# A change to a kernel

A Trainium2 kernel in raw Bass. Each change is traced through the code before it is run; then its result is given, and at the end why.

## The inputs

From the reference program:

~~~python
D_MODEL = 2048
BATCH = 1
SEQ = 512
DEPTH = 2
DEC_BATCH = 8
DEC_SEQ = 4
PAST_LEN = 512
PAGE_SIZE = 128
F32 = jnp.float32
GROUP_W = D_MODEL // 4
RET_HEADS = 4
RET_DV = GROUP_W // RET_HEADS
RET_DK = RET_DV // 2
RET_CHUNK = 128
SB_HEADS = 4
SB_HD = GROUP_W // SB_HEADS
SB_BLOCK = 128
DSA_HEADS = 4
DSA_HD = GROUP_W // DSA_HEADS
IDX_HEADS = 8
IDX_HD = 64
DSA_TOPK_MAX = 256
DSA_BLOCK = 128
DSA_CACHE_W = 2 * DSA_HD + IDX_HD
RW_HD = 64
RW_HEADS = GROUP_W // RW_HD
RW_DECAY_LORA = 96
RW_A_LORA = 96
SHIFT_W = 3 * GROUP_W + RW_DECAY_LORA + RW_A_LORA
RW_LN_EPS = 64e-5
NORM_EPS = 1e-6
ROPE_BASE = 10000.0
IN_COLS = sum(n for _, n in COL_SIZES)
kernel_name = 'hybrid_ret_sb_dsa_rwkv7_step'
_drawn_inputs = setup_inputs
def setup_inputs(seed: int = 0) -> dict:
    key = jax.random.key(seed)
    ks = jax.random.split(key, 24)
    n_pages = PAST_LEN // PAGE_SIZE
    n_used = DEC_BATCH * n_pages
    n_pool = n_used + max(1, n_used // 4)
    nrm = lambda k, s, sc: sc * jax.random.normal(k, s, F32)
    x_prompt = nrm(ks[0], (BATCH, SEQ, D_MODEL), 1.0)
    x_sample = nrm(ks[1], (DEC_BATCH, DEC_SEQ, D_MODEL), 1.0)
    cache_sb_kv = nrm(ks[2], (DEPTH, n_pool, PAGE_SIZE, 2, SB_HEADS, SB_HD), 1.0)
    cache_dsa = nrm(ks[3], (DEPTH, n_pool, PAGE_SIZE, DSA_CACHE_W), 1.0)
    state_ret = nrm(ks[4], (DEPTH, DEC_BATCH, RET_HEADS, RET_DK, RET_DV), 0.5)
    state_wkv = nrm(ks[5], (DEPTH, DEC_BATCH, RW_HEADS, RW_HD, RW_HD), 0.3)
    state_shift = nrm(ks[6], (DEPTH, DEC_BATCH, SHIFT_W), 1.0)
    page_table = jax.random.permutation(ks[7], n_pool)[:n_used].reshape(DEC_BATCH, n_pages).astype(jnp.int32)
    norm_g = 1.0 + nrm(ks[8], (DEPTH, D_MODEL), 0.02)
    w_in = nrm(ks[9], (DEPTH, D_MODEL, IN_COLS), D_MODEL ** -0.5)
    shift_mu = jax.random.uniform(ks[10], (DEPTH, SHIFT_W), F32)
    rw_w0 = jax.random.uniform(ks[11], (DEPTH, GROUP_W), F32, -3.0, 0.0)
    rw_w2 = nrm(ks[12], (DEPTH, RW_DECAY_LORA, GROUP_W), 0.5 * RW_DECAY_LORA ** -0.5)
    rw_a0 = nrm(ks[13], (DEPTH, GROUP_W), 0.1)
    rw_a2 = nrm(ks[14], (DEPTH, RW_A_LORA, GROUP_W), 0.5 * RW_A_LORA ** -0.5)
    rw_kk = 0.85 + nrm(ks[15], (DEPTH, GROUP_W), 0.05)
    rw_ka = 1.0 + nrm(ks[16], (DEPTH, GROUP_W), 0.05)
    rw_rk = nrm(ks[17], (DEPTH, RW_HEADS, RW_HD), 0.1)
    rw_lnx_w = 1.0 + nrm(ks[18], (DEPTH, GROUP_W), 0.02)
    rw_lnx_b = nrm(ks[19], (DEPTH, GROUP_W), 0.01)
    w_out = nrm(ks[20], (DEPTH, D_MODEL, D_MODEL), D_MODEL ** -0.5)
    final_g = 1.0 + nrm(ks[21], (D_MODEL,), 0.02)
    return {'x_prompt': x_prompt, 'x_sample': x_sample, 'cache_sb_kv': cache_sb_kv, 'cache_dsa': cache_dsa,
            'state_ret': state_ret, 'state_wkv': state_wkv, 'state_shift': state_shift, 'page_table': page_table,
            'norm_g': norm_g, 'w_in': w_in, 'shift_mu': shift_mu, 'rw_w0': rw_w0, 'rw_w2': rw_w2,
            'rw_a0': rw_a0, 'rw_a2': rw_a2, 'rw_kk': rw_kk, 'rw_ka': rw_ka, 'rw_rk': rw_rk,
            'rw_lnx_w': rw_lnx_w, 'rw_lnx_b': rw_lnx_b, 'w_out': w_out, 'final_g': final_g}
def setup_inputs(seed=0):
    import zlib
    import numpy as np
    out = dict(_drawn_inputs(seed))
    spreads = {}
    factors = {'rw_kk': 3.144, 'rw_lnx_w': 6.727, 'rw_lnx_b': 24.228, 'final_g': 7.618}
    for name, (base, spread) in spreads.items():
        noise = np.random.default_rng([zlib.crc32(name.encode()), seed]).standard_normal(out[name].shape)
        drawn = base * np.exp(spread * noise) if base else spread * noise
        out[name] = jnp.asarray(drawn.astype(out[name].dtype))
    for name, factor in factors.items():
        out[name] = (out[name] * factor).astype(out[name].dtype)
    return out
~~~

## The kernel

This version passes the check below. Parts that the changes do not touch are left out, as marked.

~~~python
from contextlib import ExitStack, contextmanager
import numpy as np
import concourse.bass as bass
from concourse import mybir
F32 = mybir.dt.float32
F32R = mybir.dt.float32r
I32 = mybir.dt.int32
ALU = mybir.AluOpType
ACT = mybir.ActivationFunctionType
AX = mybir.AxisListType
P = 128
D = 2048
KT = D // P
DEPTH = 2
NP = 512
NB = 8
DS = 4
NS = NB * DS
NT = NP + NS
QB = NP // P
# ... lines 21 to 24 left out
GW = 512
DSA_W = 320
SHIFT_W = 1728
LORA = 96
TOPK = 128
TOPK_S = (PAST + DS) // 4
C = 64
NC = NP // C
H8 = 8
# ... lines 34 to 46 left out
PRM_ROWS = ROW_MU + 14
def constants():
    f = np.float32
    at, parts = {}, []
    def add(name, a):
        a = np.asarray(a, f).reshape(len(a), -1)
        full = np.zeros((P, a.shape[1]), f)
        full[: len(a)] = a
        at[name] = (sum(x.shape[1] for x in parts), a.shape[1])
# ... lines 56 to 65 left out
    same = t[:, None] // DS == t[None] // DS
    dt = t[None] - t[:, None]
    add("ret_mask_s", np.stack([np.where(same & (dt >= 0), np.exp(np.maximum(dt, 0) * g), 0) for g in LOG_G], 1))
    qdec = np.zeros((P, 2, 4)); kdec = np.zeros((P, 2, 4))
    qdec[:, 0] = np.exp((i[:, None] + 1) * LOG_G); kdec[:, 0] = np.exp((P - 1 - i[:, None]) * LOG_G)
    qdec[:NS, 1] = np.exp((t[:, None] % DS + 1) * LOG_G); kdec[:NS, 1] = np.exp((DS - 1 - t[:, None] % DS) * LOG_G)
    add("qdec", qdec); add("kdec", kdec)
    pos = np.zeros((P, TT), f)
    for a in range(QB):
        pos[:, a] = a * P + i
    pos[:NS, QB] = PAST + t % DS
    inv = (1.0 / (10000.0 ** (np.arange(32, dtype=f) / f(32)))).astype(f)
    ang = (pos[:, :, None] * inv).astype(f).astype(np.float64)
    add("cos", np.cos(ang)); add("sin", np.sin(ang))
    add("cosk", np.cos(ang) * 0.125); add("sink", np.sin(ang) * 0.125)
    add("seq_of", (t[:, None] // DS == np.arange(NB)[None]))
    add("before_s", same & (t[:, None] < t[None]))
    add("dsa_neg", np.where(i[None] <= i[:, None], 0, NEG))
    row = np.arange(P) % NS
# ... lines 85 to 94 stand in the diff
AT, TABLE = constants()
@contextmanager
def stage(nc, signals):
    with nc.Block() as block:
        yield block
    nc.gpsimd.sem_clear(range(signals[0].num, signals[-1].num + 1))
    nc.all_engine_barrier()
class Steps:
    def __init__(self, engine, sem):
        self.engine, self.sem, self.n = engine, sem, 0
    def __call__(self, instruction):
# ... lines 106 to 110 left out
    def then(self, instruction):
        self(instruction)
        self.wait()
class Loads:
    def __init__(self, engine, sem):
        self.engine, self.sem, self.n = engine, sem, 0
# ... lines 117 to 162 left out
def scope(nc, ctx):
    def sb(name, shape, dt=F32):
        return ctx.enter_context(nc.sbuf_tensor(name, shape, dt))
    def ps(name, shape):
        return ctx.enter_context(nc.psum_tensor(name, shape, F32))
    return sb, ps
def turn(nc, k, name, jobs):
    turned, kept_v, kept_s = k.signals[:3]
    R = 4
    with ExitStack() as ctx:
        _, ps = scope(nc, ctx)
        banks = ps(f"{name}_banks", [P, R, 512])
        with stage(nc, k.signals) as block:
            @block.tensor
            def _(pe):
                for n, (pieces, _) in enumerate(jobs):
# ... lines 179 to 182 left out
                    for piece in pieces:
                        rows, cols = piece.shape
                        last = pe.transpose(banks[0:cols, n % R, at:at + rows], piece, k.c("ident")[0:rows, 0:rows])
                        at += rows
                    last.then_inc(turned, 1)
            def copies(engine, copy, kept, odd):
                for n, (_, outs) in enumerate(jobs):
                    if n % 2 != odd:
                        continue
                    engine.wait_ge(turned, n + 1)
# ... lines 193 to 196 left out
            def _(dve):
                copies(dve, dve.tensor_copy, kept_v, 0)
            @block.scalar
            def _(act):
                copies(act, act.copy, kept_s, 1)
HALF_K = KT // 2
# ... lines 203 to 209 left out
def project(nc, k, l, name, weights, tiles, source, keep, gates=()):
# ... lines 211 to 215 left out
    with ExitStack() as ctx:
        _, ps = scope(nc, ctx)
        psum = ps(f"{name}_psum", [P, 2, 2, 512])
        with stage(nc, k.signals) as block:
            @block.sync
            def _(sp):
                for u in range(pieces):
                    col, width, twice = tiles[u // 2]
                    half = slice(HALF_K * (u % 2), HALF_K * (u % 2) + HALF_K)
                    if u >= 4:
                        sp.wait_ge(parted, u - 3)
                    dst = k.raw[:, u % 4, :, :]
# ... lines 228 to 314 left out
        sb, _ = scope(nc, ctx)
# ... lines 316 to 319 left out
            def _(act):
                for t in range(KT):
                    act.copy(hi[:, t, :], k.mixT[:, t, :]).then_inc(rounded, 1)
            @block.vector
            def _(dve):
                for t in range(KT):
                    dve.wait_ge(rounded, t + 1)
                    dve.tensor_tensor(lo[:, t, :], k.mixT[:, t, :], hi[:, t, :], ALU.subtract)
        weight_buffers(k, "out", sb)
        project(nc, k, l, "out", k.w_out, [(P * i, P, False) for i in range(KT)], (hi, lo), None)
def load_x(nc, k):
    with ExitStack() as ctx:
        sb, _ = scope(nc, ctx)
        rows = sb("x_rows", [P, 2, D])
        for a in range(TT):
            n = P if a < QB else NS
            arrived, = k.signals[:1]
            with stage(nc, k.signals) as block:
                @block.sync
                def _(sp):
                    src = k.x_prompt.rearrange("b t d -> (b t) d")[a * P:a * P + n] if a < QB else k.x_sample.rearrange("b t d -> (b t) d")
                    sp.dma_start(rows[0:n, a % 2, :], src).then_inc(arrived, 16)
                    sp.wait_ge(arrived, 16)
            turn(nc, k, f"xin{a}", [([rows[0:n, a % 2, P * (4 * q + i):P * (4 * q + i + 1)] for i in range(4)],
                 [(lambda b, n=n: b[:, 0:4 * n].rearrange("p (i t) -> p i t", t=n), k.xT[:, 4 * q:4 * q + 4, a * P:a * P + n])]) for q in range(4)])
def norm(nc, k, name, gains, out):
    squared, summed, scaled, powered, logged, normed, rounded, parted = k.signals[:8]
    with ExitStack() as ctx:
        sb, ps = scope(nc, ctx)
        sq = sb(f"{name}_sq", [P, 2, NT])
        rs = sb(f"{name}_rs", [P, NT])
# ... lines 351 to 365 left out
            def _(pe):
                for t in range(KT):
                    pe.wait_ge(squared, t + 1)
                    pe.matmul(sums[:, 0, :], k.c("ones"), sq[:, t % 2, 0:NP], start=(t == 0), stop=(t == KT - 1))
                    pe.matmul(sums[:, 1, 0:NS], k.c("ones"), sq[:, t % 2, NP:NT], start=(t == 0), stop=(t == KT - 1)).then_inc(summed, 1)
# ... lines 371 to 387 left out
        sb, _ = scope(nc, ctx)
        rows = sb("prm_rows", [PRM_ROWS, P])
        loaded, cleared = k.signals[:2]
        with stage(nc, k.signals) as block:
            @block.vector
            def _(dve):
                dve.memset(rows[:, :], 0.0).then_inc(cleared, 1)
# ... lines 395 to 398 left out
                def full(row, ap, n):
                    load(rows[row:row + n, :], ap[bass.ds(l, 1)].rearrange("a (n p) -> (a n) p", p=P))
# ... lines 401 to 413 left out
    moved, = k.signals[:1]
    with stage(nc, k.signals) as block:
        @block.sync
        def _(sp):
            a, b = k.x_spill.rearrange("p (k t) -> p k t", t=NT), k.xT[:, :, :]
            (sp.dma_start(b, a) if back else sp.dma_start(a, b)).then_inc(moved, 16)
            sp.wait_ge(moved, 16)
def store_y(nc, k):
    with ExitStack() as ctx:
        sb, _ = scope(nc, ctx)
        rows = sb("fg_rows", [KT, P])
# ... lines 425 to 427 left out
        moved, = k.signals[:1]
        with stage(nc, k.signals) as block:
            @block.sync
            def _(sp):
                sp.dma_start(rows[:, :], k.final_g.rearrange("(n p) -> n p", p=P)).then_inc(moved, 16)
                sp.wait_ge(moved, 16)
# ... lines 434 to 441 left out
                def _(sp):
                    dst = k.y_prompt.rearrange("b t d -> (b t) d")[a * P:a * P + n] if a < QB else k.y_sample.rearrange("b t d -> (b t) d")
                    sp.dma_start(dst, y[0:n, :]).then_inc(moved, 16)
                    sp.wait_ge(moved, 16)
# ... lines 446 to 448 left out
        def _(dve):
            for i in range(3):
                dve.tensor_tensor(k.mixT[:, first + i, :], k.mixT[:, first + i, :], k.ft[:, g + i, :], ALU.mult)
        @block.gpsimd
        def _(pool):
            pool.tensor_tensor(k.mixT[:, first + 3, :], k.mixT[:, first + 3, :], k.ft[:, g + 3, :], ALU.mult)
# ... lines 455 to 459 left out
    ft = k.ft
    with ExitStack() as ctx:
        sb, ps = scope(nc, ctx)
# ... lines 463 to 466 left out
        state = sb("ret_state", [P, 2, 2 * P])
# ... lines 468 to 476 left out
        turned, loaded = k.signals[:2]
# ... lines 478 to 529 left out
        scored, masked, made, kept, grown, carried, stored = k.signals[:7]
# ... lines 531 to 561 left out
                def _(act):
                    for c in range(QB):
                        act.wait_ge(made, c + 1)
                        act.copy(k.mixT[:, 0:4, c * P:c * P + P], p_out[:, c % 2, :].rearrange("p (h t) -> p h t", h=4)).then_inc(kept, 1)
# ... lines 566 to 588 left out
        scored, masked, made, grown, spread, advanced, copied, stored = k.signals[:8]
# ... lines 590 to 618 left out
                def _(act):
                    act.wait_ge(made, 1)
                    act.copy(k.mixT[:, 0:4, NP:NT], p_out[:, 0:4 * NS].rearrange("p (h t) -> p h t", h=4)).then_inc(copied, 1)
# ... lines 622 to 653 left out
    squared, summed, scaled, powered, normed, logged = k.signals[:6]
    with ExitStack() as ctx:
        _, ps = scope(nc, ctx)
# ... lines 657 to 669 left out
            def _(pe):
                for i in range(4):
                    pe.wait_ge(squared, i + 1)
                    pe.matmul(sums[:, i % 2, 0, :], k.c("ones"), k.scratch[:, i % 2, 0:NP], start=True, stop=True)
                    pe.matmul(sums[:, i % 2, 1, 0:NS], k.c("ones"), k.scratch[:, i % 2, NP:NT], start=True, stop=True).then_inc(summed, 1)
# ... lines 675 to 684 left out
    ft = k.ft
    with ExitStack() as ctx:
        sb, ps = scope(nc, ctx)
# ... lines 688 to 694 left out
        scored, split, shrunk, logged, summed_up, weighted, exped, applied, kept, stored, own, stepped = k.signals[:12]
# ... lines 696 to 698 left out
        def blk(t, h, b, lo=0, hi=None):
# ... lines 700 to 781 left out
                            last = pool.tensor_tensor(w, w, k.c("before"), ALU.mult)
# ... lines 783 to 802 left out
                                dve.tensor_tensor(g[:, 0:P], g[:, 0:P], k.c("before"), ALU.mult).then_inc(logged, 1)
# ... lines 804 to 811 left out
    ft = k.ft
# ... lines 813 to 815 left out
        sb, ps = scope(nc, ctx)
# ... lines 817 to 826 left out
        loaded, turned, copied_s, copied_v, scored = k.signals[0:2], *k.signals[2:6]
# ... lines 828 to 837 left out
            def _(sp):
                load_pages(sp, 0, turned, PAGES)
# ... lines 840 to 870 left out
            def _(dve):
                copies(dve, dve.tensor_copy, copied_v, 0)
            @block.scalar
            def _(act):
                copies(act, act.copy, copied_s, 1)
        scaled, shrunk, missed, summed, weighted, done = k.signals[:6]
        paged = lambda t: t[:, 0:4, :]
        new = lambda t: t[0:NS, 4, :]
        z = (p_z[:, 0, :].rearrange("p (g c) -> p g c", g=4), p_z[0:NS, 1, 0:COLS])
        both = (paged, new)
# ... lines 881 to 927 left out
            def _(sp):
                load_pages(sp, 1, applied, 1)
# ... lines 930 to 942 left out
            def _(act):
                act.wait_ge(applied, NB)
                act.copy(k.mixT[:, 4:8, NP:NT], p_out[:, 0:COLS].rearrange("p (h t) -> p h t", h=4))
def take_top(dve, step, rounds, top, score, work):
    for r in range(rounds):
        src = score if r == 0 else work
# ... lines 949 to 951 left out
    ft = k.ft
    with ExitStack() as ctx:
        sb, ps = scope(nc, ctx)
# ... lines 955 to 962 left out
        stored, cleared, weighed = k.signals[:3]
        with stage(nc, k.signals) as block:
            @block.sync
            def _(sp):
                store = Loads(sp, stored)
                store(k.p_dsa[bass.ds(l, 1), 0].rearrange("a (n p) w -> p (a n) w", p=P), tm[:, 0:QB, 0:DSA_W])
                store(k.s_dsa[bass.ds(l, 1)].rearrange("a n t w -> (a n t) w"), tm[0:NS, QB, 0:DSA_W])
                store.wait()
            @block.gpsimd
            def _(pool):
                pool.memset(ikz[64:128, 0, :], 0.0)
                pool.memset(ikz[0:64, 1, :], 0.0)
            @block.vector
            def _(dve):
                for r in range(2):
                    dve.tensor_copy(ikz[64 * r:64 * r + 64, r, :], ft[64 * r:64 * r + 64, 6, 0:NP])
                dve.tensor_scalar(tm[:, 0:QB, 320:328], tm[:, 0:QB, 320:328], 8 ** -0.5, None, ALU.mult)
                dve.tensor_scalar(tm[0:NS, QB, 320:328], tm[0:NS, QB, 320:328], 8 ** -0.5, None, ALU.mult)
# ... lines 981 to 984 left out
    ft = k.ft
    with ExitStack() as ctx:
        sb, ps = scope(nc, ctx)
# ... lines 988 to 990 left out
        top = sb("dsa_top", [P, 8])
# ... lines 992 to 999 left out
        multiplied, rectified, added, looked, biased, exped, normed, turned, copied, applied, kept, own = k.signals[:12]
# ... lines 1001 to 1099 left out
    ft = k.ft
# ... lines 1101 to 1103 left out
        sb, ps = scope(nc, ctx)
# ... lines 1105 to 1108 left out
        stored, loaded, own, zeroed = k.signals[:4]
# ... lines 1110 to 1119 left out
            def _(pool):
                pool.memset(iq[:, :, :, :, :], 0.0)
                pool.memset(qs[:, :, :, :], 0.0).then_inc(zeroed, 1)
# ... lines 1123 to 1131 left out
                dve.tensor_tensor(wx[:, :, :], k.c("spread")[0:NS].rearrange("p (s c) -> p s c", s=NB),
                                  wv[:, :].unsqueeze(2).to_broadcast([NS, NB, P]), ALU.mult)
# ... lines 1134 to 1246 left out
                def _(act):
                    act.wait_ge(biased, 1)
                    act.activation(logit[:, :], logit[:, :], ACT.Exp, bias=small[:, 0:1], accum_out=small[:, 1:2]).then_inc(exped, 1)
                    act.wait_ge(applied, NB)
                    act.copy(k.mixT[:, 8:12, NP:NT], p_out[:, 0:P].rearrange("p (h t) -> p h t", h=4))
# ... lines 1252 to 1266 left out
R_SLOT, WL_SLOT, K_SLOT, V_SLOT, AL_SLOT, RG_SLOT = 0, 4, 5, 9, 13, 14
# ... lines 1268 to 1271 left out
        sb, _ = scope(nc, ctx)
        k.bonus = sb("rw_bonus", [P, 4, NT])
        k.kr = sb("rw_kr", [P, 4, NC, 2, C])
        k.bk = sb("rw_bk", [P, 4, NC, 2, C])
        k.ends = sb("rw_ends", [P, 4, NC])
# ... lines 1277 to 1284 left out
def token_shift(nc, k, l):
    ft = k.ft
    with ExitStack() as ctx:
        sb, _ = scope(nc, ctx)
        rows = sb("ts_rows", [NB, SHIFT_W])
# ... lines 1290 to 1296 left out
            def _(sp):
                sp.dma_start(rows[:, :], k.state_shift[bass.ds(l, 1)].rearrange("a n w -> (a n) w")).then_inc(loaded, 16)
                sp.wait_ge(loaded, 16)
# ... lines 1300 to 1303 left out
        width = {s: (LORA if s in (WL_SLOT, AL_SLOT) else P) for s in range(14)}
        at = 0
# ... lines 1306 to 1313 left out
            def _(sp):
                store = Loads(sp, loaded)
                store(k.p_shift[bass.ds(l, 1)].rearrange("a n w -> (a n) w"), last_p[:, :])
                store(k.s_shift[bass.ds(l, 1)].rearrange("a n w -> (a n) w"), last_s[:, :])
                store.wait()
# ... lines 1319 to 1333 left out
def rwkv_vectors(nc, k, l, outer):
    ft = k.ft
    sb, _ = scope(nc, outer)
    logw = sb("rv_logw", [P, 4, NT])
    beta = sb("rv_beta", [P, 4, NT])
# ... lines 1339 to 1341 left out
    with ExitStack() as ctx:
        sb2, ps = scope(nc, ctx)
# ... lines 1344 to 1349 left out
            def _(sp):
                load = Loads(sp, loaded)
                load(lora[:, 0, :], k.rw_w2[bass.ds(l, 1)].rearrange("a r c -> (a r) c"))
                load(lora[:, 1, :], k.rw_a2[bass.ds(l, 1)].rearrange("a r c -> (a r) c"))
# ... lines 1354 to 1392 left out
        squared, summed, bounded, inverted, stepped, logged = k.signals[:6]
        with stage(nc, k.signals) as block:
            @block.vector
            def _(dve):
                step = Steps(dve, stepped)
                for i in range(4):
# ... lines 1399 to 1410 left out
                    dve.wait_ge(summed, 2 * i + 2)
# ... lines 1412 to 1415 left out
            def _(pe):
                for i in range(4):
                    for u in range(2):
# ... lines 1419 to 1423 left out
                        pe.matmul(prod[:, u, 1, 0:NS], k.c("head_ones"), tmp[:, u, NP:NT], start=True, stop=True).then_inc(summed, 1)
            @block.scalar
            def _(act):
                for i in range(4):
                    act.wait_ge(bounded, 2 * i + 2)
                    inverse_root(act, logged, tmp[:, 0, :], scale=KK_SCALE, at=i).then_inc(inverted, 1)
        lam = sb2("rv_lam", [P, 2, NP])
        exps = sb2("rv_exps", [P, 2, 3, NP])
        summed, shifted, exped, used, ended = k.signals[:5]
        with stage(nc, k.signals) as block:
            @block.vector
            def _(dve):
                for i in range(5):
                    if i < 4:
# ... lines 1438 to 1440 left out
                        dve.tensor_tensor_scan(lam[:, i % 2, :], k.c("chunk_in"), w, 0.0, ALU.mult, ALU.add).then_inc(summed, 1)
                        dve.wait_ge(summed, i + 1)
                        dve.tensor_tensor(tmp[:, i % 2, 0:NP], lam[:, i % 2, :], w, ALU.subtract).then_inc(shifted, 1)
                    if i >= 1:
# ... lines 1445 to 1452 left out
                        dve.tensor_copy(k.ends[:, j, :], up[:, :, C - 1]).then_inc(used, 1)
            @block.scalar
            def _(act):
                for i in range(4):
                    if i >= 2:
                        act.wait_ge(used, i - 1)
                    act.wait_ge(summed, i + 1)
# ... lines 1460 to 1465 left out
def rwkv_samples(nc, k, l):
    HALF = 32
    with ExitStack() as ctx:
        sb, _ = scope(nc, ctx)
        rows = sb("rs_rows", [NS, 6, GW])
# ... lines 1471 to 1473 left out
        state = sb("rs_state", [P, HALF, C])
# ... lines 1475 to 1477 left out
        other = sb("rs_other", [P, DS, HALF])
# ... lines 1479 to 1482 left out
        with stage(nc, k.signals) as block:
            @block.sync
            def _(sp):
                sp.dma_start(k.sample_rows, rows[:, :, :].rearrange("p v c -> p (v c)")).then_inc(stored, 16)
# ... lines 1487 to 1501 left out
            def _(dve):
# ... lines 1503 to 1509 left out
                for t in range(DS):
# ... lines 1511 to 1513 left out
                    step.then(dve.tensor_tensor(Z, sa[:, :].unsqueeze(2).to_broadcast([P, HALF, C]), over_i(t, 5), ALU.mult))
# ... lines 1515 to 1518 left out
                    step.then(dve.tensor_reduce(y[:, t, :], Z, AX.X, ALU.add))
            @block.gpsimd
            def _(pool):
                pool.wait_ge(stepped, 3)
                for t in range(DS):
                    if t >= 1:
                        pool.wait_ge(stepped, 3 + 8 * (t - 1) + 6)
                    pool.tensor_tensor(outer[:, :, :], mine[:, t, :].unsqueeze(2).to_broadcast([P, HALF, C]),
                                       vec[:, t, 2, :].unsqueeze(1).to_broadcast([P, HALF, C]), ALU.mult).then_inc(grown, 1)
        turn(nc, k, "rsy", [([yrow[:, P * i:P * i + P] for i in range(4)], [(side_by_side(NS, 4), k.y_sample_t[:, :, :])])])
def rwkv_chunks(nc, k, l):
# ... lines 1530 to 1701 stand in the diff
                store = Loads(sp, k.signals[0])
                for h in range(H8):
                    r = h % 2
                    store(k.p_wkv[bass.ds(l, 1), 0, h].rearrange("a i j -> (a i) j"), outT[C * r:C * r + C, h // 2, C * r:C * r + C])
                store.wait()
            @block.vector
            def _(dve):
                dve.tensor_copy(ft[:, R_SLOT:R_SLOT + 4, NP:NT], k.y_sample_t[:, :, :])
def rwkv_out(nc, k):
    ft = k.ft
    with ExitStack() as ctx:
        sb, ps = scope(nc, ctx)
        sq = sb("ro_sq", [P, NT])
        sums = ps("ro_sums", [P, 2, 2, 512])
        summed, centered, squared, scaled, powered, stepped, logged = k.signals[:7]
        halves = ((0, NP, 0), (NP, NT, 1))
        with stage(nc, k.signals) as block:
            @block.tensor
            def _(pe):
                for i in range(4):
# ... lines 1722 to 1725 left out
                    last.then_inc(summed, 1)
# ... lines 1727 to 1729 left out
                    last.then_inc(summed, 1)
            @block.scalar
            def _(act):
                for i in range(4):
                    act.wait_ge(scaled, 2 * i + 2)
                    inverse_root(act, logged, sq[:, :], at=i).then_inc(powered, 1)
            @block.vector
            def _(dve):
                step = Steps(dve, stepped)
                for i in range(4):
                    y, out = ft[:, R_SLOT + i, :], k.mixT[:, 12 + i, :]
                    dve.wait_ge(summed, 2 * i + 1)
# ... lines 1742 to 1745 left out
                    dve.wait_ge(summed, 2 * i + 2)
# ... lines 1747 to 1759 left out
def build(nc, tensors, groups="ABCD", probe=None):
    k = Core(tensors)
    with ExitStack() as ctx, nc.allow_non_contiguous_dma(reason="rows of a few values"):
        sb, _ = scope(nc, ctx)
        k.signals = [ctx.enter_context(nc.semaphore(f"signal_{i}")) for i in range(24)]
# ... lines 1765 to 1777 left out
            def _(sp):
                load = Loads(sp, arrived)
                load(k.table[:, :], k.consts)
                load(k.pages[:, :], k.page_table.rearrange("a b -> (a b)").unsqueeze(0))
                load.wait()
            @block.vector
            def _(dve):
                dve.memset(k.mixT[:, :, :], 0.0)
# ... lines 1786 to 1789 left out
        with nc.Fori(0, DEPTH) as l:
            with ExitStack() as layer:
# ... lines 1792 to 1813 left out
                if probe is not None:
                    moved, = k.signals[:1]
                    with stage(nc, k.signals) as block:
                        @block.sync
                        def _(sp):
                            sp.dma_start(probe[bass.ds(l, 1)].rearrange("a p n -> (a p) n"), k.mixT[:, :, :].rearrange("p k t -> p (k t)")).then_inc(moved, 16)
                            sp.wait_ge(moved, 16)
# ... lines 1821 to 1844 left out
~~~

## The check

Each version is built for the chip and then run in the instruction-level simulator with its race detector on. The run must end, and the outputs must be finite and agree with the reference within bounds. A version can fail by a data race, a semaphore race, a deadlock, NaN or inf, wrong values, a read of memory that it has not written, or a refusal by the build. The simulator fills memory that was never written with NaN and refuses most reads of bytes that still belong to an earlier tile.

## Change 1, to the kernel above

~~~diff
--- before.py
+++ after.py
@@ -85,10 +85,11 @@
     add("dsa_neg_s", np.where((row[:, None] // DS == t[None] // DS) & (t[None] <= row[:, None]), 0, NEG))
     rt = np.arange(NS) % DS
     add("spread", (rt[:, None, None] == row[None, None] % DS) & (np.arange(NB)[None, :, None] == row[None, None] // DS))
-    j = np.arange(C)
-    half = np.concatenate([j[:, None] < j[None], j[:, None] <= j[None]], 1)
-    add("wy_mask", np.concatenate([half, half], 0))
-    add("block16", j[:, None] // 16 == j[None] // 16)
+    j, u = i[:, None] % C, np.arange(C)[None]
+    add("block_before", (j < u) & (j // 16 == u // 16))
+    add("block_earlier", j // 16 < u // 16)
+    add("chunk_before", j < u)
+    add("chunk_upto", j <= u)
     add("chunk_in", np.broadcast_to(np.arange(NP) % C != 0, (P, NP)))
     add("half0", (i % 2 == 0)[:, None]); add("half1", (i % 2 == 1)[:, None])
     return at, np.concatenate(parts, 1)
@@ -1530,172 +1531,239 @@
     ft = k.ft
     with ExitStack() as ctx:
         sb, ps = scope(nc, ctx)
-        state = sb("rc_state", [P, 4, P])
-        vpad = sb("rc_vpad", [P, 4, 2 * C])
-        bkz = sb("rc_bkz", [P, 2, 4, 2 * C])
-        gm = sb("rc_gm", [P, H8, 2 * C])
-        bkt = sb("rc_bkt", [P, H8, P])
-        uvz = sb("rc_uvz", [P, H8, C])
-        uv = sb("rc_uv", [P, H8, C])
-        names = "n_block n_blockT n_rest n_restT n2 n2T n4 n4T n8T d1 d2 d3 d4 d4T r rT r1 r2T q1 invT x ys".split()
-        m = {n: sb(f"rc_{n}", [C, H8, C]) for n in names}
+        state = sb("rc_state", [P, 2, 4, P])
+        x_mat, u_mat = sb("rc_x", [P, 4, P]), sb("rc_u", [P, 4, P])
+        own = {n: sb(f"rc_{n}", [P, 2, 4, P]) for n in "a b c e f g k_kappa v_rows beta_rows k_rows".split()}
+        zeroed = [own[n][:] for n in ("a", "b", "c", "e", "f", "k_kappa")]
+        spare = ft[:, WL_SLOT:V_SLOT, :].rearrange("p s t -> p (s t)")
+        spare = [spare[:, 8 * P * i:8 * P * (i + 1)].rearrange("p (q j t) -> p q j t", q=2, j=4) for i in range(2)]
+        zeroed += spare
+        held = dict(beta="a", n4="a", rT="a", k="b", n4T="b", dT="b", v="c", inv="c",
+                    blockT="e", n2="e", n8T="e", r1="e", block="f", n2T="f", r="f", d="g", total="g")
+        mats = {n: own[b] for n, b in held.items()} | {n: own[n] for n in ("k_kappa", "v_rows", "beta_rows", "k_rows")}
+        mats.update(kappa=spare[0], restT=spare[1], r2T=spare[1])
+        beta_r, k_r = sb("rc_beta_r", [P, 2, 4, C]), sb("rc_k_r", [P, 2, 4, C])
         banks = ExitStack()
         _, ps = scope(nc, banks)
-        p_g = ps("rc_p_g", [P, 2, 512])
-        pa, pb, pc, pd, px, py = (ps(f"rc_p{i}", [P, 512]) for i in range(6))
-        top = lambda t: t[0:C, :].rearrange("p (h c) -> p h c", h=H8)
-        eye = k.c("ident")[0:C, 0:C].unsqueeze(1).to_broadcast([C, H8, C])
-        blk = k.c("block16")[0:C].unsqueeze(1).to_broadcast([C, H8, C])
-        cleared, = k.signals[:1]
-        with stage(nc, k.signals) as block:
-            @block.vector
-            def _(dve):
-                for t in (state, bkz, uvz):
-                    dve.memset(t[:], 0.0)
-                dve.memset(vpad[:, :, 0:C], 0.0)
-                dve.tensor_copy(vpad[:, :, C:2 * C], ft[:, V_SLOT:V_SLOT + 4, 0:C])
-        made, by_v, by_s, by_p, padded = k.signals[:5]
-        for c in range(NC):
+        bank = [[ps(f"rc_p{q}{n}", [P, 512]) for n in "wxyz"] for q in range(2)]
+        pairs = lambda t: t[:, :].rearrange("p (j f) -> p j f", j=4)
+        mask = lambda name: k.c(name).unsqueeze(1).to_broadcast([P, 4, C])
+        eye = k.c("ident").unsqueeze(1).to_broadcast([P, 4, P])
+        LOW, UP = slice(0, C), slice(C, P)
+        with stage(nc, k.signals) as block:
+            @block.vector
+            def _(dve):
+                dve.memset(state[:], 0.0)
+                for t in zeroed[0::2]:
+                    dve.memset(t, 0.0)
+            @block.gpsimd
+            def _(pool):
+                for t in zeroed[1::2]:
+                    pool.memset(t, 0.0)
+        made, by_v, by_s, by_p = (k.signals[2 * i:2 * i + 2] for i in range(4))
+        advanced, advanced_v, advanced_s = k.signals[8:11]
+        def spread(copy, dst, src):
+            for rows in (LOW, UP):
+                last = copy(dst[rows, :, rows], src[rows])
+            return last
+        for c in range(0, NC, 2):
             with stage(nc, k.signals) as block:
                 @block.tensor
                 def _(pe):
-                    done = Steps(pe, made)
-                    def heads(out, lhs, rhs):
-                        for h in range(H8):
-                            last = pe.matmul(out[0:C, C * h:C * h + C], lhs[:, h, :], rhs[:, h, :], start=True, stop=True)
-                        return last
-                    for j in range(4):
-                        src = vpad[:, j, :] if c == 0 else ft[:, V_SLOT + j, C * (c - 1):C * (c + 1)]
-                        last = pe.transpose(pd[:, P * j:P * j + P], src, k.c("ident"))
-                    done(last)
-                    pe.wait_ge(padded, 2)
-                    for h in range(H8):
-                        last = pe.matmul(p_g[:, h // 4, P * (h % 4):P * (h % 4) + P], bkz[:, h % 2, h // 2, :],
-                                         k.kr[:, h // 2, c].rearrange("p u t -> p (u t)"), start=True, stop=True)
-                    done(last)
-                    pe.wait_ge(by_v, 2)
-                    for h in range(H8):
-                        last = pe.transpose(pa[0:C, C * h:C * h + C], gm[0:C, h, 0:C], k.c("ident")[0:C, 0:C])
-                    done(last)
-                    for h in range(H8):
-                        last = pe.transpose(p_g[:, h // 4, P * (h % 4):P * (h % 4) + P], bkz[:, h % 2, h // 2, :], k.c("ident"))
-                    done(last)
-                    pe.wait_ge(by_v, 5)
-                    pe.wait_ge(by_p, 2)
-                    done(heads(pb, m["n_blockT"], m["n_block"]))
-                    done(heads(pc, m["n_block"], m["n_blockT"]))
-                    pe.wait_ge(by_v, 6)
-                    pe.wait_ge(by_s, 2)
-                    done(heads(pa, m["n2T"], m["n2"]))
-                    done(heads(pb, m["n2"], m["n2T"]))
-                    done(heads(pc, m["n2T"], m["d1"]))
-                    pe.wait_ge(by_v, 8)
-                    pe.wait_ge(by_s, 3)
-                    done(heads(pa, m["n4"], m["n4T"]))
-                    done(heads(pb, m["n4T"], m["d2"]))
-                    pe.wait_ge(by_v, 9)
-                    pe.wait_ge(by_s, 4)
-                    done(heads(pc, m["n8T"], m["d3"]))
-                    pe.wait_ge(by_v, 10)
-                    done(heads(pa, m["n_restT"], m["d4"]))
-                    done(heads(pb, m["d4"], m["n_restT"]))
-                    for h in range(H8):
-                        last = pe.transpose(pc[0:C, C * h:C * h + C], m["d4"][:, h, :], k.c("ident")[0:C, 0:C])
-                    done(last)
-                    for j in range(4):
-                        pe.matmul(px[0:C, P * j:P * j + P], k.kr[:, j, c, 0, :], state[:, j, :], start=(j == 0), stop=False, skip_group_check=True)
-                    for h in range(H8):
-                        last = pe.matmul(px[0:C, C * h:C * h + C], gm[:, h, 0:C], uvz[:, h, :], start=False, stop=(h == H8 - 1), skip_group_check=True)
-                    done(last)
-                    pe.wait_ge(by_v, 12)
-                    pe.wait_ge(by_s, 6)
-                    done(heads(pd, m["r"], m["rT"]))
-                    pe.wait_ge(by_s, 7)
-                    done(heads(pa, m["r2T"], m["r1"]))
-                    pe.wait_ge(by_v, 13)
-                    done(heads(pb, m["q1"], m["d4T"]))
-                    pe.wait_ge(by_v, 14)
-                    pe.wait_ge(by_s, 8)
-                    done(heads(pc, m["invT"], m["x"]))
-                    pe.wait_ge(by_v, 15)
-                    for j in range(4):
-                        pe.matmul(py[0:C, P * j:P * j + P], k.kr[:, j, c, 1, :], state[:, j, :], start=(j == 0), stop=False, skip_group_check=True)
-                    for h in range(H8):
-                        last = pe.matmul(py[0:C, C * h:C * h + C], gm[:, h, C:2 * C], uv[:, h, :], start=False, stop=(h == H8 - 1), skip_group_check=True)
-                    done(last)
-                    for h in range(H8):
-                        last = pe.matmul(pd[:, C * h:C * h + C], bkt[:, h, :], uv[:, h, :], start=True, stop=True)
-                    done(last)
-                    pe.wait_ge(by_s, 9)
-                    for j in range(4):
-                        last = pe.transpose(pa[:, C * j:C * j + C], m["ys"][:, 2 * j:2 * j + 2, :].rearrange("p h i -> p (h i)"), k.c("ident")[0:C, 0:C])
-                    done(last)
+                    done = [Steps(pe, s) for s in made]
+                    moved = Steps(pe, advanced)
+                    def products(q, n, left, right):
+                        pe_in, pe_by = mats[left], mats[right]
+                        for j in range(4):
+                            last = pe.matmul(bank[q][n][:, P * j:P * j + P], pe_in[:, q, j, :], pe_by[:, q, j, :], start=True, stop=True)
+                        done[q](last)
+                    def turned(q, n, name):
+                        for j in range(4):
+                            last = pe.transpose(bank[q][n][:, P * j:P * j + P], mats[name][:, q, j, :], k.c("ident"))
+                        done[q](last)
+                    def against(q, n, name):
+                        for j in range(4):
+                            last = pe.matmul(bank[q][n][:, P * j:P * j + P], mats[name][:, q, j, :],
+                                             k.kr[:, j, c + q].rearrange("p x t -> p (x t)"), start=True, stop=True)
+                        done[q](last)
+                    def summed(out, width, terms):
+                        for j in range(4):
+                            for i, (left, right) in enumerate(terms):
+                                last = pe.matmul(out[:, width * j:width * j + width], left[:, j, :], right(j), start=(i == 0), stop=(i == len(terms) - 1))
+                        moved(last)
+                    def full(t):
+                        return lambda j: t[:, j, :]
+                    def x_products(q):
+                        summed(bank[q][1], P, ((mats["kappa"][:, q], full(state[:, q])), (mats["k_kappa"][:, q], full(mats["v_rows"][:, q]))))
+                    for q in range(2):
+                        pe.wait_ge(by_v[q], 1)
+                        against(q, 0, "beta")
+                    for q in range(2):
+                        pe.wait_ge(by_s[q], 1)
+                        against(q, 1, "k")
+                    for q in range(2):
+                        pe.wait_ge(by_s[q], 2)
+                        turned(q, 2, "v")
+                    for q in range(2):
+                        pe.wait_ge(by_v[q], 2)
+                        turned(q, 3, "blockT")
+                    for q in range(2):
+                        pe.wait_ge(by_v[q], 3)
+                        pe.wait_ge(by_s[q], 3)
+                        products(q, 2, "blockT", "block")
+                        pe.wait_ge(by_v[q], 4)
+                        products(q, 3, "block", "blockT")
+                    for q in range(2):
+                        pe.wait_ge(by_v[q], 7)
+                        pe.wait_ge(by_s[q], 4)
+                        products(q, 2, "n2T", "n2")
+                        products(q, 3, "n2", "n2T")
+                        turned(q, 0, "beta")
+                        pe.wait_ge(by_v[q], 9)
+                        turned(q, 1, "k")
+                    for q in range(2):
+                        pe.wait_ge(by_s[q], 6)
+                        products(q, 0, "n2T", "d")
+                        pe.wait_ge(by_v[q], 10)
+                        products(q, 2, "n4", "n4T")
+                    for q in range(2):
+                        pe.wait_ge(by_v[q], 11)
+                        products(q, 3, "n4T", "d")
+                    for q in range(2):
+                        pe.wait_ge(by_v[q], 12)
+                        pe.wait_ge(by_s[q], 8)
+                        products(q, 0, "n8T", "d")
+                    for q in range(2):
+                        pe.wait_ge(by_v[q], 13)
+                        products(q, 2, "restT", "d")
+                        products(q, 3, "d", "restT")
+                        turned(q, 0, "d")
+                    for q in range(2):
+                        pe.wait_ge(by_s[q], 9)
+                        pe.wait_ge(by_v[q], 14)
+                        products(q, 2, "r", "rT")
+                    pe.wait_ge(by_p[0], 1)
+                    x_products(0)
+                    for q in range(2):
+                        pe.wait_ge(by_v[q], 15)
+                        pe.wait_ge(by_p[q], 2)
+                        products(q, 3, "r2T", "r1")
+                    for q in range(2):
+                        pe.wait_ge(by_v[q], 16)
+                        pe.wait_ge(by_s[q], 10)
+                        products(q, 0, "total", "dT")
+                    for q in range(2):
+                        if q == 1:
+                            pe.wait_ge(advanced_v, 3)
+                            pe.wait_ge(by_p[1], 1)
+                            x_products(1)
+                        pe.wait_ge(by_s[q], 11)
+                        pe.wait_ge(advanced_s, 2 * q + 1)
+                        summed(bank[q][2], P, ((mats["inv"][:, q], full(x_mat)),))
+                        pe.wait_ge(advanced_v, 3 * q + 1)
+                        summed(bank[q][3], P, ((mats["beta_rows"][:, q], full(u_mat)), (mats["k_rows"][:, q], full(mats["v_rows"][:, q]))))
+                        summed(bank[q][0], C, ((state[:, q], lambda j: k.kr[:, j, c + q, 1, :]), (u_mat, lambda j: beta_r[:, q, j, :]),
+                                               (mats["v_rows"][:, q], lambda j: k_r[:, q, j, :])))
                 @block.gpsimd
                 def _(pool):
-                    for r in range(2):
-                        pool.tensor_copy(bkz[64 * r:64 * r + 64, r, :, :], k.bk[64 * r:64 * r + 64, :, c].rearrange("p j u t -> p j (u t)")).then_inc(padded, 1)
-                    pool.wait_ge(by_v, 2)
-                    pool.tensor_tensor(m["n_blockT"][:], gm[0:C, :, 0:C], blk, ALU.mult).then_inc(by_p, 1)
-                    pool.wait_ge(by_p, 1)
-                    pool.tensor_tensor(m["n_restT"][:], gm[0:C, :, 0:C], m["n_blockT"][:], ALU.subtract).then_inc(by_p, 1)
+                    done = [Steps(pool, s) for s in by_p]
+                    for q in range(2):
+                        done[q](spread(pool.tensor_copy, mats["kappa"][:, q], k.kr[:, :, c + q, 0, :]))
+                    for q in range(2):
+                        pool.wait_ge(by_s[q], 9)
+                        pool.wait_ge(by_p[q], 1)
+                        pool.wait_ge(by_p[1], 1)
+                        done[q](pool.tensor_tensor(mats["r1"][:, q], mats["r"][:, q], eye, ALU.add))
                 @block.scalar
                 def _(act):
-                    done = Steps(act, by_s)
-                    def keep(n, out, src):
-                        act.wait_ge(made, n)
-                        done(act.copy(out, src))
-                    act.wait_ge(made, 4)
-                    done(act.copy(bkt[:, :, :], p_g[:, :, :].rearrange("p b (h f) -> p (b h) f", h=4)))
-                    keep(6, m["n2T"][:], top(pc))
-                    keep(8, m["n4T"][:], top(pb))
-                    keep(10, m["n8T"][:], top(pa))
-                    keep(14, m["rT"][:], top(pb))
-                    keep(15, m["d4T"][:], top(pc))
-                    keep(17, m["r2T"][:], top(pd))
-                    keep(16, m["x"][:], top(px))
-                    keep(21, m["ys"][:], top(py))
-                    act.wait_ge(made, 23)
-                    done(act.copy(ft[:, R_SLOT:R_SLOT + 4, C * c:C * c + C], pa[:, 0:4 * C].rearrange("p (j t) -> p j t", j=4)))
+                    done = [Steps(act, s) for s in by_s]
+                    moved = Steps(act, advanced_s)
+                    def keep(q, after, name, n):
+                        act.wait_ge(made[q], after)
+                        done[q](act.copy(mats[name][:, q], pairs(bank[q][n])))
+                    for q in range(2):
+                        done[q](spread(act.copy, mats["k"][:, q], k.bk[:, :, c + q, 1, :]))
+                    for q in range(2):
+                        done[q](spread(act.copy, mats["v"][:, q], ft[:, V_SLOT:V_SLOT + 4, C * (c + q):C * (c + q + 1)]))
+                    for q in range(2):
+                        keep(q, 3, "v_rows", 2)
+                    for q in range(2):
+                        keep(q, 6, "n2T", 3)
+                    for q in range(2):
+                        keep(q, 9, "n4", 2)
+                        keep(q, 9, "beta_rows", 0)
+                    for q in range(2):
+                        keep(q, 10, "k_rows", 1)
+                    for q in range(2):
+                        keep(q, 12, "n8T", 2)
+                    for q in range(2):
+                        keep(q, 15, "r", 2)
+                    for q in range(2):
+                        keep(q, 17, "dT", 0)
+                    act.wait_ge(advanced, 1)
+                    moved(act.copy(x_mat[:], pairs(bank[0][1])))
+                    for q in range(2):
+                        keep(q, 20, "inv", 0)
+                    for q in range(2):
+                        if q == 1:
+                            act.wait_ge(advanced, 5)
+                            moved(act.copy(x_mat[:], pairs(bank[1][1])))
+                        act.wait_ge(advanced, 4 * q + 4)
+                        moved(act.copy(ft[:, R_SLOT:R_SLOT + 4, C * (c + q):C * (c + q + 1)], bank[q][0][:, 0:4 * C].rearrange("p (j t) -> p j t", j=4)))
                 @block.vector
                 def _(dve):
-                    done = Steps(dve, by_v)
-                    dve.wait_ge(made, 1)
-                    dve.tensor_copy(uvz[C:P, :, :], pd[C:P, :].rearrange("p (h i) -> p h i", h=H8))
-                    done(dve.tensor_copy(uv[C:P, :, :], pd[C:P, :].rearrange("p (h i) -> p h i", h=H8)))
-                    dve.wait_ge(made, 2)
-                    for b in range(2):
-                        last = dve.tensor_tensor(gm[:, 4 * b:4 * b + 4, :], p_g[:, b, :].rearrange("p (h t) -> p h t", h=4),
-                                                 k.c("wy_mask").unsqueeze(1).to_broadcast([P, 4, 2 * C]), ALU.mult)
-                    done(last)
-                    dve.wait_ge(made, 3)
-                    done.then(dve.tensor_tensor(m["n_block"][:], top(pa), blk, ALU.mult))
-                    done(dve.tensor_tensor(m["n_rest"][:], top(pa), m["n_block"][:], ALU.subtract))
-                    done(dve.tensor_tensor(m["d1"][:], m["n_block"][:], eye, ALU.add))
-                    dve.wait_ge(made, 5)
-                    done(dve.tensor_copy(m["n2"][:], top(pb)))
-                    dve.wait_ge(made, 7)
-                    done(dve.tensor_copy(m["n4"][:], top(pa)))
-                    dve.wait_ge(made, 9)
-                    done.then(dve.tensor_tensor(m["d2"][:], top(pc), m["d1"][:], ALU.add))
-                    dve.wait_ge(made, 11)
-                    done.then(dve.tensor_tensor(m["d3"][:], top(pb), m["d2"][:], ALU.add))
-                    dve.wait_ge(made, 12)
-                    done(dve.tensor_tensor(m["d4"][:], top(pc), m["d3"][:], ALU.add))
-                    dve.wait_ge(made, 13)
-                    done(dve.tensor_copy(m["r"][:], top(pa)))
-                    done.then(dve.tensor_tensor(m["r1"][:], top(pa), eye, ALU.add))
-                    dve.wait_ge(made, 18)
-                    done(dve.tensor_tensor(m["q1"][:], top(pa), m["r1"][:], ALU.add))
-                    dve.wait_ge(made, 19)
-                    done(dve.tensor_copy(m["invT"][:], top(pb)))
-                    dve.wait_ge(made, 20)
-                    done(dve.tensor_copy(uv[0:C, :, :], top(pc)))
-                    dve.wait_ge(made, 22)
-                    done.then(dve.tensor_tensor(state[:], state[:], pd[:, :].rearrange("p (j f) -> p j f", j=4), ALU.add))
-                    done(dve.tensor_tensor(state[:], state[:], k.ends[:, :, c].unsqueeze(2).to_broadcast([P, 4, P]), ALU.mult))
+                    done = [Steps(dve, s) for s in by_v]
+                    moved = Steps(dve, advanced_v)
+                    kappas, rs = (lambda t: pairs(t)[:, :, 0:C]), (lambda t: pairs(t)[:, :, C:P])
+                    def masked(q, name, src, m):
+                        for rows in (LOW, UP):
+                            last = dve.tensor_tensor(mats[name][rows, q, :, rows], kappas(src)[rows], mask(m)[rows], ALU.mult)
+                        done[q](last)
+                    def keep(q, after, name, n):
+                        dve.wait_ge(made[q], after)
+                        done[q](dve.tensor_copy(mats[name][:, q], pairs(bank[q][n])))
+                    def add(q, after, name, n, other):
+                        dve.wait_ge(made[q], after)
+                        done[q](dve.tensor_tensor(mats[name][:, q], pairs(bank[q][n]), other, ALU.add))
+                    for q in range(2):
+                        done[q](spread(dve.tensor_copy, mats["beta"][:, q], k.bk[:, :, c + q, 0, :]))
+                    for q in range(2):
+                        dve.wait_ge(made[q], 1)
+                        masked(q, "blockT", bank[q][0], "block_before")
+                    for q in range(2):
+                        keep(q, 4, "block", 3)
+                        add(q, 4, "d", 3, eye)
+                    for q in range(2):
+                        masked(q, "restT", bank[q][0], "block_earlier")
+                        done[q](dve.tensor_tensor(beta_r[:, q], rs(bank[q][0]), mask("chunk_upto"), ALU.mult))
+                        keep(q, 6, "n2", 2)
+                    for q in range(2):
+                        masked(q, "k_kappa", bank[q][1], "chunk_before")
+                        done[q](dve.tensor_tensor(k_r[:, q], rs(bank[q][1]), mask("chunk_upto"), ALU.mult))
+                    for q in range(2):
+                        keep(q, 10, "n4T", 3)
+                    for q in range(2):
+                        add(q, 11, "d", 0, mats["d"][:, q])
+                    for q in range(2):
+                        add(q, 13, "d", 3, mats["d"][:, q])
+                    for q in range(2):
+                        add(q, 14, "d", 0, mats["d"][:, q])
+                    for q in range(2):
+                        keep(q, 16, "rT", 3)
+                    for q in range(2):
+                        keep(q, 18, "r2T", 2)
+                    for q in range(2):
+                        add(q, 19, "total", 3, mats["r1"][:, q])
+                    for q in range(2):
+                        dve.wait_ge(advanced, 4 * q + 2)
+                        moved(dve.tensor_copy(u_mat[:], pairs(bank[q][2])))
+                        dve.wait_ge(advanced, 4 * q + 3)
+                        new = state[:, 1 - q]
+                        moved.then(dve.tensor_tensor(new, state[:, q], pairs(bank[q][3]), ALU.add))
+                        moved(dve.tensor_tensor(new, new, k.ends[:, :, c + q].unsqueeze(2).to_broadcast([P, 4, P]), ALU.mult))
         banks.close()
-        outT = sb("rc_outT", [P, 4, P])
-        turn(nc, k, "rc_state", [([state[:, j, :] for j in range(4)], [(lambda b: b[:, :].rearrange("p (j f) -> p j f", j=4), outT[:, :, :])])])
+        outT = x_mat
+        turn(nc, k, "rc_state", [([state[:, 0, j, :] for j in range(4)], [(lambda b: b[:, :].rearrange("p (j f) -> p j f", j=4), outT[:, :, :])])])
         with stage(nc, k.signals) as block:
             @block.sync
             def _(sp):
~~~

### Trace

1. Hunks in order.
   - `constants()`: `wy_mask` (128 columns) and `block16` (64) go; `block_before`, `block_earlier`, `chunk_before` and `chunk_upto` (64 columns each, 128 rows) come.
   - Buffers: ten `own` tensors [P,2,4,P], `x_mat`, `u_mat`, `beta_r`, `k_r`, a two-slot `state`, and two spares inside `ft` slots 4..8.
   - PSUM: `bank[q][n]`, eight one-bank tensors.
   - Semaphores: `made`, `by_v`, `by_s`, `by_p` as pairs on signals 0..7; `advanced`, `advanced_v`, `advanced_s` on 8..10, of 24.
   - PE, Pool, ACT and DVE programs are rewritten for two chunks per stage.
   - Tail: `outT = x_mat`, `state[:, 0, j, :]`.

2. Space. The old tensors held 2048+2048+4096+4096+4096+2048+2048 bytes plus 22×2048, with 2048 for `outT`: 67584 per partition. The new ones hold 4096+4096+40960+4096 = 53248. The table grows 64 columns, 256 bytes, for the whole kernel; the peak elsewhere lies in omitted lines. PSUM is 8×2 KiB, all eight banks, and `banks.close()` precedes `turn`, which takes four. Spares need 2×8×128 = 2048 columns; five slots of 544 give 2720.

3. Do the spares destroy live data? They cover `WL_SLOT` and `K_SLOT`, not `V_SLOT` 9. The chunk code reads `k.kr`, `k.bk`, `k.ends` and the V slots. `rwkv_samples` fills `k.y_sample_t`, which this function copies at its end, so its reads come earlier. The printed lines of `rwkv_out` use R slots. No printed later reader of slots 4..8 remains.

4. PE's `made[q]` count, with bank: 1 beta·kr (0), 2 k·kr (1), 3 v turned (2), 4 blockT turned (3), 5 n2 (2), 6 n2T (3), 7 n4 (2), 8 n4T (3), 9 beta turned (0), 10 k turned (1), 11 n2·d (0), 12 n8T (2), 13 n4·d (3), 14 n8·d (0), 15 r (2), 16 rT (3), 17 dT (0), 18 r2T (2), 19 r2·r1 (3), 20 inv (0).
   - DVE `by_v[q]`: 1 beta, 2 blockT, 3 block, 4 d, 5 restT, 6 beta_r, 7 n2, 8 k_kappa, 9 k_r, 10 n4T, 11, 12 and 13 d, 14 rT, 15 r2T, 16 total.
   - ACT `by_s[q]`: 1 k, 2 v, 3 v_rows, 4 n2T, 5 n4, 6 beta_rows, 7 k_rows, 8 n8T, 9 r, 10 dT, 11 inv. Pool: 1 kappa, 2 r1.
   - Every `keep` and `add` threshold is at or after its producer, for example `keep(q, 9, "n4", 2)` against 7, and `add(q, 13, "d", 3, ...)` against 13.

5. Can PE overwrite a bank still being read? Bank 0: write 9 follows `by_v` 7, past restT and beta_r; 11 follows `by_s` 6; 14 follows `by_v` 12, past the read numbered 11; 17 follows 13; 20 follows `by_s` 10. Bank 1: write 10 follows `by_v` 9; x follows `by_s` 9, past 7. Bank 2: 5 after `by_s` 3, 7 after `by_v` 7, 12 after `by_s` 6, 15 after `by_s` 8, 18 after `by_s` 9, u after `by_v` 16. Bank 3: 6 after `by_v` 4, 8 after `by_s` 4, 13 after `by_v` 11, 16 after 13, 19 after 15, the state sum after 16. Where ACT and DVE both read a bank, a PE write waiting on the earlier reader separates them. The Trainium skill's PSUM page makes any two engines on one bank and quadrant a hazard; none is left unordered.

6. The aliases. `a`: n4 lands after 9, past beta's last read; rT after 16, past n4's read at 12. `b`: n4T after 10, dT after 17. `c`: inv after 20, v read at 3. `e`: n2 after 6, n8T after 12 (n2 last read at 8), r1 after `by_s` 9, hence made 15, past n8T's read at 14. `f`: n2T after 6, r after 15, past n2T's read at 11. `g`: total after 19, d last read at 17. `spare[1]`: r2T after 18, restT read at 15 and 16. The order rests on PE completing matmuls in program order, as the TensorE page states.

7. DVE reading its own results needs a semaphore by the VectorE page. `d` at 11 reads the value of `by_v` 4; made 11 lies behind PE's wait for 9. The adds at 13 and 14 lie behind waits for 11 and 12. `moved.then` covers the in-place scale. The q=1 sum reads `state[:, 1]`; `advanced` 7 lies behind PE's `advanced_v` 3. Pool's r1 waits `by_s[q]` 9.

8. The serial tail. `advanced`: x0 1, u0 2, sum0 3, y0 4, x1 5, u1 6, sum1 7, y1 8. DVE waits 2, 3, 6, 7 and ACT waits 1, 4, 5, 8. `advanced_v` is 1..3 then 4..6, and PE waits 1, 3, 4. `advanced_s` is x0 1, y0 2, x1 3, y1 4, and PE waits 1 and 3. `x_mat` is rewritten after 5, past its read at 2; `u_mat` after 6, past its read at 4; `state[:, 0]` after 7, past its reads at 1 and 4. Each semaphore has one incrementing engine.

9. Is there a cycle? The suspect is PE for q=0 waiting on `by_v[0]` 9: DVE must first do n2 for q=1, needing made[1] 6, issued in the preceding loop. ACT needs made[0] 9 for n4, issued before that wait. For `by_v[0]` 10, made[0] 10 is already issued. ACT's stop at `advanced` 1 needs x0, issued before 19. Inv for both q needs made[1] 20, issued before the tail. At q=1, x1 precedes the `advanced_s` 3 wait. No cycle closes.

10. Unwritten or stale off-diagonal bytes? `blockT`, `restT`, `k_kappa`, beta, k, v and kappa write only diagonal halves. `zeroed` covers a, b, c, e, f, k_kappa and both spares, split between DVE and Pool in an earlier stage. Later contents are products or sums of block-diagonal matrices, so the corners stay zero for the next pair. `g` is always written whole.

11. Algebra. blockT is the s<t part within 16, and `products` gives left.T@right: n2, n2T, n4, n4T and n8T match the old forms, and total = r1 + r2·r1 with inv = total.T@dT matches invT. x, u and the state sum stay block diagonal. y comes as [(r i), t], the old transposed result, with `chunk_upto` masking both beta_r and k_r. In `summed`, each column group closes before the next start, so clearing the bank's bits loses no partial sum. The last trip, c=6, touches chunks 6 and 7, and q=1 leaves the final state in slot 0, as the tail reads.

12. Legality. `masked` has one PSUM input and one SBUF mask; Pool touches only SBUF; all writes are fp32. Mask slices [rows] align with their 64-row halves. The two spread copies signal on the second; Pool's cores each finish the first before it.

13. The riskiest new access is the reuse of `e` by r1, closed by `pool.wait_ge(by_s[q], 9)`. What remains open is the unseen effect of 256 table bytes and of omitted readers of the ft slots. The forecast is a pass.

Verdict before the run: it passes the check (chance of passing: 88 in 100).

### Result

The version passed the check.

## Why change 1 passed

A near version failed with a data race:

~~~text
RaceCondition: Serialization hazard (Pool instruction with Q7 core 0 reading SBUF partitions 64-79 then Pool instruction with Q7 core 4 reading SBUF partitions 64-79): the earlier instruction is Pool instruction #40 and engine Pool is only synchronized with Pool instructions through #36 when the current instruction issues; two Q7 cores both reading, or both writing, the same 16 SBUF partitions at the same time can corrupt data and hang the Pool engine (seen on trn2 hardware). Make the Pool engine wait for the earlier instruction's completion before it issues the current one.
Earlier instruction:
[cut]
~~~

From that version to this one:

~~~diff
--- before.py
+++ after.py
@@ -1672,4 +1672,6 @@
                     for q in range(2):
                         pool.wait_ge(by_s[q], 9)
+                        pool.wait_ge(by_p[q], 1)
+                        pool.wait_ge(by_p[1], 1)
                         done[q](pool.tensor_tensor(mats["r1"][:, q], mats["r"][:, q], eye, ALU.add))
                 @block.scalar
~~~

The place most easily broken is Pool's own queue. `spread(pool.tensor_copy, mats["kappa"][:, q], ...)` issues a copy on `UP = slice(C, P)`, so its operand starts at partition 64 and Q7 core 0 takes 64-79. The following `r1` `tensor_tensor` starts at partition 0, so core 4 takes 64-79. The Trainium skill's GPSIMD page says consecutive Pool instructions are no barrier between cores. The deciding rule comes from the message: two cores must not both read, or both write, the same 16 partitions at once.

`pool.wait_ge(by_s[q], 9)` does not supply the order. ACT's `r` depends on beta, k and v; kappa first enters in `x_products`, after that point. The near version had only this wait, and the message names core 0 then core 4 on 64-79, with Pool #40 not covered by synchronization through #36. The earlier instruction's text is cut, but the UP kappa copies are the only Pool instructions in this stage whose reads start at partition 64, so it is one of them.

`pool.wait_ge(by_p[q], 1)` and `pool.wait_ge(by_p[1], 1)` close it: each UP copy carries the increment of its q, and for q=0 both counts are awaited before `r1`. The LOW copies use cores 0-3 on 0-63, the same cores as `r1`, so they need no further wait. The two `r1` instructions share one core map. The chip itself was not run.

The trace in hindsight. The forecast was right, but the trace did not close the real risk. Steps 4 to 10 order the banks, aliases and waits soundly and carried the verdict. Step 7 mentions only "Pool's r1 waits `by_s[q]` 9" and never tests the two `by_p` waits before it; step 12 considers Pool's cores only within one pair of copies; step 13 ranks the reuse of `e` as riskiest. None compares the start-64 copy with the start-0 `r1`. Step 2's table growth and step 3's `ft` readers rested on left-out lines; the pass settles both for the simulator.

To carry over. Where a Pool instruction on partitions from 64 is followed by one from 0 over all 128, and both read or both write them, check that Pool waits for the first one's completion, by a wait or an explicit drain, before it issues the second, since the same 16 partitions fall to different Q7 cores; a wait on another engine's count helps only if that count depends on it.
